# A change to a kernel

A Trainium2 kernel in Tile. Each change is traced through the code before it is run; then its result is given, and at the end why.

## The inputs

From the reference program:

~~~python
D_MODEL = 1024
BATCH = 1
SEQ = 256
DEPTH = 1
PLE_DIM = 256
D_CONF = D_MODEL // 2
D_SC = D_MODEL // 2
N_GROUPS_CONF = 8
N_GROUPS_SC = 8
CONF_KERNEL = 31
SC_KERNEL = 3
FFN_KERNEL = 3
D_FF = 2816
EPS = 1e-6
W_IN_COLS = 2 * D_CONF + 3 * D_SC + 2 * D_MODEL
HEAD_DIM = 64
SWA_Q_HEADS = 8
SWA_KV_HEADS = 2
SWA_GROUP = SWA_Q_HEADS // SWA_KV_HEADS
WINDOW = 128
DIFF_HEADS = 4
DIFF_V_DIM = 2 * HEAD_DIM
SWA_WIDTH = SWA_Q_HEADS * HEAD_DIM
DIFF_WIDTH = DIFF_HEADS * DIFF_V_DIM
MIX_WIDTH = SWA_WIDTH + DIFF_WIDTH
QA_COLS = SWA_Q_HEADS * HEAD_DIM
KA_COLS = SWA_KV_HEADS * HEAD_DIM
VA_COLS = SWA_KV_HEADS * HEAD_DIM
QB_COLS = DIFF_HEADS * 2 * HEAD_DIM
KB_COLS = DIFF_HEADS * 2 * HEAD_DIM
VB_COLS = DIFF_HEADS * DIFF_V_DIM
IN_COLS = QA_COLS + KA_COLS + VA_COLS + QB_COLS + KB_COLS + VB_COLS
Q_BLOCK = 128
D_FF_2 = 4 * D_MODEL
CONV_WIDTH = 3
_drawn_inputs = setup_inputs
def setup_inputs(seed=0):
    out = dict(first_inputs(seed))
    for name, value in second_inputs(seed + 1).items():
        if name != "x":
            out[name + "_2"] = value
    return out
def setup_inputs(seed=0):
    import zlib
    import numpy as np
    out = dict(_drawn_inputs(seed))
    spreads = {}
    factors = {'b_gate': 8.0,
     'ln_a_b': 4.768,
     'conv_f_b': 4.076,
     'g_ple': 5.335,
     'diff_lq1_2': 6.161,
     'diff_lk1_2': 5.218,
     'conv_b_2': 3.421,
     'diff_lq2_2': 64.0,
     'diff_lk2_2': 64.0}
    for name, (base, spread) in spreads.items():
        noise = np.random.default_rng([zlib.crc32(name.encode()), seed]).standard_normal(out[name].shape)
        drawn = base * np.exp(spread * noise) if base else spread * noise
        out[name] = __import__('jax').numpy.asarray(drawn.astype(out[name].dtype))
    for name, factor in factors.items():
        out[name] = (out[name] * factor).astype(out[name].dtype)
    return out
~~~

## The kernel

This version passes the check below. Parts that the changes do not touch are left out, as marked.

~~~python
import heapq
import math
from contextlib import ExitStack
import numpy as np
import concourse.bass as bass
import concourse.tile as tile
from concourse import mybir
from concourse._compat import with_exitstack
from concourse.masks import make_identity
F32 = mybir.dt.float32
F32R = mybir.dt.float32r
AF = mybir.ActivationFunctionType
ALU = mybir.AluOpType
AX = mybir.AxisListType
P = 128
T = 256
DM = 1024
EPS = 1e-6
NEG = -1.0e37
LAMBDA_INIT = 0.8 - 0.6 * math.exp(0.0)
GROUP = 8
def _alibi(n):
    def pow2(m):
        start = 2.0 ** (-8.0 / m)
        return [start ** (i + 1) for i in range(m)]
    if math.log2(n).is_integer():
        s = pow2(n)
    else:
        c = 2 ** int(math.floor(math.log2(n)))
        s = pow2(c) + pow2(2 * c)[0::2][: n - c]
    return [float(v) for v in np.array(sorted(s, reverse=True), dtype=np.float32)]
SLOPES = _alibi(12)
QA_PERM = [h * 64 + d for c in range(4) for h in (c, c + 4) for d in range(64)]
LAG1, LAG2 = 3, 5
def _blocks(name, ms, ks):
    return [(name, k, m) for k in ks for m in ms]
def _order():
# ... lines 38 to 46 left out
    for n, nk in (("w_ple", 2), ("w_b_out", 4), ("w_a_out", 4), ("w_o", 8)):
        for j in range(0, 8, 2):
            o[n, j] = _blocks(n, (j,), range(nk)) + _blocks(n, (j + 1,), range(nk))
            if n == "w_o" and j == 2:
                o[n, 0] = _blocks(n, range(4), r8)
                del o[n, 2]
    def ffn(up, down, n, lag, first, whole):
        o[up, 0] = _blocks(up, [m for j in range(first) for m in (j, n + j)], r8)
        for j in range(first, n):
            o[up, j] = _blocks(up, (j,), r8) + _blocks(up, (n + j,), r8)
            if j >= lag:
                o[down, j - lag] = _blocks(down, r8, (j - lag,))
        for k in range(n - lag, n):
            o[down, k] = _blocks(down, r8, (k,))
# ... lines 61 to 74 left out
ORDER = _order()
# ... lines 76 to 93 left out
GROUPS = _groups()
NBLK = sum(len(g) for g in GROUPS)
VECS = [
# ... lines 97 to 103 left out
VOFF = {}
# ... lines 105 to 108 left out
NV = _o
def _dist():
    q = np.arange(P)[:, None]
    k = np.arange(P)[None, :]
    diag = np.where(q >= k, q - k, -NEG).astype(np.float32)
    prev = (q + P - k).astype(np.float32)
    prev_w = np.where(q + P - k < 128, prev, -NEG).astype(np.float32)
    return np.ascontiguousarray(
        np.stack([np.concatenate([diag, prev_w, diag], 1), np.concatenate([diag, prev, diag], 1)], 1)
    )
ACT_SETS = (AF.Sigmoid, AF.Silu, AF.Gelu_apprx_tanh, AF.Exp)
LOG = []
def MARK(plan, key):
    LOG.append(("mark", str(key), plan.now, plan.clock["dve"], plan.clock["act"]))
class Plan:
    def __init__(self):
        self.clock = dict.fromkeys(("pe", "dve", "act", "pool", "dma"), 0.0)
        self.written, self.read = {}, {}
        self.now, self.heap, self.waiting, self.n, self.busy = 0.0, [], [], 0, False
        self.fill = {"dve": [], "act": []}
        self.table = None
    def at(self, tiles):
        return max([self.written.get(t.tensor.name, 0.0) for t in tiles], default=0.0)
    def op(self, eng, cost, outs, ins):
# ... lines 133 to 149 left out
    def spawn(self, gen):
        try:
            y = next(gen)
        except StopIteration:
            return
        if callable(y):
            self.waiting.append((y, gen))
        elif isinstance(y, str):
            self.fill[y].append(gen)
        else:
            self.n += 1
            at = self.now + y if isinstance(y, (int, float)) else self.at(y) - 0.15
            heapq.heappush(self.heap, (at, self.n, gen))
    def _ready(self):
        moved = True
        while moved:
            moved = False
            for i, (c, g) in enumerate(self.waiting):
                if c():
                    del self.waiting[i]
                    self.spawn(g)
                    moved = True
                    break
    def _idle(self, limit):
        for e, gens in self.fill.items():
            if gens and self.clock[e] < limit:
                return e
        return None
    def work(self, until=0.0):
        if self.busy:
            return
        self.busy = True
        self._ready()
        while True:
            limit = max(self.now, until)
            if self.heap and self.heap[0][0] <= limit:
                at, _, g = heapq.heappop(self.heap)
                self.now = max(self.now, at)
                self.spawn(g)
            else:
                e = self._idle(limit + 0.1)
                if e is None:
                    break
                self.now = max(self.now, min(until, self.clock[e]))
                self.spawn(self.fill[e].pop(0))
            self._ready()
        self.busy = False
    def until(self, cond):
        self.busy = True
        self._ready()
        while not cond():
            e = self._idle(self.heap[0][0] if self.heap else math.inf)
            if e is None:
                at, _, g = heapq.heappop(self.heap)
                self.now = max(self.now, at)
                self.spawn(g)
            else:
                self.now = max(self.now, self.clock[e])
                self.spawn(self.fill[e].pop(0))
            self._ready()
        self.busy = False
class Engine:
    def __init__(self, plan, name, eng):
        self.plan, self.name, self.eng = plan, name, eng
    def __getattr__(self, op):
        f = getattr(self.eng, op)
        def call(*args, **kw):
            r = f(*args, **kw)
            out = kw["out"] if "out" in kw else args[0]
            outs = [out] + [kw[k] for k in ("accum_out",) if k in kw]
            rest = list(args[0 if "out" in kw else 1 :]) + [kw[k] for k in kw if k not in ("out", "accum_out")]
            ins = [a for a in rest if hasattr(a, "tensor")]
            self.plan.op(self.name, self.cost(op, out, ins, args, kw), outs, ins)
            return r
        return call
# ... lines 225 to 254 left out
def block_kernel(ctx: ExitStack, tc: tile.TileContext, w, xT, pT, vec, dist, gpost, out):
    nc = tc.nc
    plan = Plan()
    V, S, G, TE, D = (
# ... lines 259 to 263 left out
    cpool = ctx.enter_context(tc.tile_pool(name="cpool", bufs=1))
    wpool = ctx.enter_context(tc.tile_pool(name="wpool", bufs=3))
    ap = ctx.enter_context(tc.tile_pool(name="ap", bufs=1))
    ps = ctx.enter_context(tc.tile_pool(name="ps", bufs=8, space=bass.MemoryType.PSUM))
    ctx.enter_context(tc.manual_schedule())
    uid = [0]
    def nm(s):
        uid[0] += 1
        return f"{s}{uid[0]}"
    class Bank:
        def __init__(self):
            self.t = ps.tile([P, 512], F32, tag="ps", name=nm("ps"))
            self.open = False
        def __getitem__(self, k):
            return self.t[k]
        def half(self, i):
            return self.t[:, i * T : (i + 1) * T]
        def pair(self):
            return self.t.rearrange("p (a t) -> p a t", a=2)
        def first(self):
            r = not self.open
            self.open = True
            return r
    NC = 79
    def cf():
        return ap.tile([P, T], F32, tag="c", name=nm("cf"), bufs=NC)
    def cr():
        return ap.tile([P, T], F32R, tag="c", name=nm("cr"), bufs=NC)
    def pair():
        return ap.tile([P, 2, T], F32, tag="pair", name=nm("pair"), bufs=10)
    def small(n, tag="small", bufs=12):
        return ap.tile([P, n], F32, tag=tag, name=nm(tag), bufs=bufs)
    raw, split = {}, {}
    offs = [0]
    for g in GROUPS:
        offs.append(offs[-1] + len(g))
    nload, nsplit, pos = [0], [0], [0, 0]
    LEAD, HL = 4, 6
    pool_lo = [0]
    def ring(tag, i, bufs, dtype):
        t = wpool.tile([P, GROUP * P], dtype, tag=tag, name=f"{tag}{i}", bufs=bufs)
        names[tag, i] = t.tensor.name
        old = names.pop((tag, i - bufs), None)
        plan.read[t.tensor.name] = plan.read.get(old, 0.0)
        return t
    names = {}
    POOL_LO, PL1, PL2, LIVE = 8, 0, 0, 4
    def load_to(g):
        while nload[0] <= min(g, len(GROUPS) - 1):
            i = nload[0]
            n = len(GROUPS[i])
            t = ring("raw", i, 4, F32)
            src = w[offs[i] * P * P : offs[i + 1] * P * P].rearrange("(p f) -> p f", p=P)
            D.dma_start(out=t[:, : n * P], in_=src)
            raw[i] = t
            nload[0] += 1
    def split_task(i):
# ... lines 321 to 323 left out
        hi = ring("hi", i, HL, F32R)
        S.copy(hi[:, :n], t[:, :n])
        yield [hi]
        lo = ring("lo", i, HL, F32R)
        e = G if pool_lo[0] and i % 8 < pool_lo[0] else V
        e.tensor_tensor(lo[:, :n], t[:, :n], hi[:, :n].bitcast(F32), op=ALU.subtract)
        split[i] = (hi, lo)
        if i >= 4:
            load_to(i + 4)
    def split_to(g):
        while nsplit[0] <= min(g, len(GROUPS) - 1):
            load_to(nsplit[0])
            plan.spawn(split_task(nsplit[0]))
            nsplit[0] += 1
    def block(b, n=1):
        g, i = pos
        if i == 0:
            split_to(g + LEAD)
            if g not in split:
                plan.until(lambda: g in split)
        assert GROUPS[g][i] == b, (GROUPS[g][i], b)
        hi, lo = split[g]
        r = (hi[:, i * P : (i + n) * P], lo[:, i * P : (i + n) * P])
        i += n
        if i == len(GROUPS[g]):
            split.pop(g)
            g, i = g + 1, 0
        pos[0], pos[1] = g, i
        return r
    def mmul(o, lhsT, rhs, first, last, cost=None):
        TE.matmul(o, lhsT=lhsT, rhs=rhs, start=first, stop=last, skip_group_check=True)
    def run(key, dst, xs, lastk, hook=None):
        MARK(plan, key)
        for n, b in enumerate(ORDER[key]):
            _, k, m = b
            if hook:
                hook(n, k)
            if xs[k] is None:
                plan.until(lambda: xs[k] is not None)
            wh, wl = block(b)
            xh, xl = xs[k]
            plan.work(plan.at((wh, wl, xh, xl)))
            bank, i = dst[m]
            o = bank.half(i)
            mmul(o, wh, xh, bank.first(), False)
            mmul(o, wh, xl, False, False)
            mmul(o, wl, xh, False, k == lastk)
    vt = cpool.tile([P, NV], F32, name="vt")
    gm = cpool.tile([P, 8], F32, name="gm")
    x = [cf() for _ in range(8)]
    D.dma_start(out=gm, in_=vec[:, VOFF["g_mix"] : VOFF["g_mix"] + 8])
    D.dma_start(out=x[0], in_=xT[0])
    load_to(2)
    D.dma_start(out=x[1], in_=xT[1])
    load_to(3)
    ident = cpool.tile([P, P], F32, name="ident")
    make_identity(nc, ident)
    ones = cpool.tile([P, P], F32, name="ones")
    G.memset(ones, 1.0)
    ones512 = cpool.tile([P, P], F32, name="ones512")
    G.memset(ones512, 1.0 / 512)
    means = {}
    for d in (1024, 512, 128):
        m = cpool.tile([P, 1], F32, name=f"mean{d}")
        G.memset(m, 1.0 / d)
        means[d] = m
    mh = cpool.tile([P, 8], F32, name="mh")
    G.memset(mh, -0.5)
    dt = cpool.tile([P, 2, 3 * P], F32, name="dt")
    def preload(func):
        S.activation(small(1, "pre", 1), mh[:, :1], func)
    pt = [None, None]
    def vec1(name, i):
        return vt[:, VOFF[name] + i : VOFF[name] + i + 1]
    def split_task2(src, store, i):
        hi, lo = cr(), cr()
        S.copy(hi, src)
        yield [hi]
        V.tensor_tensor(lo, src, hi.bitcast(F32), op=ALU.subtract)
        store[i] = hi, lo
    def lo_scaled(src, hi, scale, store, i, s=None):
        yield [hi]
        lo = cr()
        V.scalar_tensor_tensor(lo, src, scale, hi.bitcast(F32), op0=ALU.mult, op1=ALU.subtract)
        store[i] = hi, lo
        if s is not None:
            plan.spawn(s.later(src))
    class Sum:
        def __init__(self, n, eng=None):
            self.acc, self.left, self.eng = None, n, eng or G
        def add(self, t):
            if self.acc is None:
                self.acc = t
            else:
                n = cf()
                self.eng.tensor_tensor(n, self.acc, t, op=ALU.add)
                self.acc = n
            self.left -= 1
        def square(self, src, **kw):
            t = cf()
            S.activation(t, src, AF.Square, **kw)
            self.add(t)
        def later(self, src, **kw):
            yield "act"
            self.square(src, **kw)
        def done(self):
            return self.left == 0
        def mean(self, q, d, col=0):
            for h in range(2):
                TE.matmul(
                    q[:, col + h : col + h + 1], lhsT=self.acc[:, h * P : (h + 1) * P], rhs=means[d],
                    start=True, stop=True,
                )
    def rstd(src, n, add=None):
        v = small(n)
        V.tensor_scalar(v, src, EPS, None, op0=ALU.add)
        r = small(n)
        G.tensor_tensor(r, v, mh[:, :n], op=ALU.pow)
        return r
    def spread_mm(q, r2):
        for h in range(2):
            TE.matmul(
                q[:, h * P : (h + 1) * P], lhsT=r2[:, h : h + 1].to_broadcast([P, P]), rhs=ident,
                start=True, stop=True,
            )
    def norm_task(s, d, box, keep=True):
        yield s.done
        yield [s.acc]
        q = Bank()
        s.mean(q, d)
        yield [q.t]
        r = rstd(q[:, :2], 2)
        yield [r]
        spread_mm(q[:, T:], r)
        if keep:
            yield [q.t]
            o = cf()
            S.copy(o, q[:, T:])
            box[0] = o
        else:
            box[0] = q[:, T:]
    def need(box):
        if box[0] is None:
            plan.until(lambda: box[0] is not None)
        return box[0]
    def bc2(r):
        return r.unsqueeze(1).to_broadcast([P, 2, T])
    def evac_pair(q, r):
        u = pair()
        V.tensor_tensor(u, q.pair(), bc2(r), op=ALU.mult)
        return u
    s1, r1 = Sum(8), [None]
    xs = [None] * 8
    def take_x(c):
        hi, lo = cr(), cr()
        S.activation(hi, x[c], AF.Identity, scale=gm[:, c : c + 1])
        V.scalar_tensor_tensor(lo, x[c], gm[:, c : c + 1], hi.bitcast(F32), op0=ALU.mult, op1=ALU.subtract)
        xs[c] = (hi, lo)
        s1.square(x[c])
    plan.spawn(norm_task(s1, DM, r1))
    xn = [None] * 8
    def xn_task():
        yield lambda: r1[0] is not None
        yield [r1[0]]
        ts, hs = [], []
        for c in range(9):
            if c < 8:
                t = cf()
                V.scalar_tensor_tensor(t, x[c], gm[:, c : c + 1], r1[0], op0=ALU.mult, op1=ALU.mult)
                hi = cr()
                S.copy(hi, t)
                ts.append(t)
                hs.append(hi)
# ... lines 497 to 504 left out
    for g, cs in ((0, (2,)), (1, (3,)), (2, (4, 5)), (3, (6, 7))):
# ... lines 506 to 512 left out
    D.dma_start(out=vt, in_=vec)
    qs = [Bank() for _ in range(4)]
    def hook_a(n, k):
        if n % 8 in (2, 6):
            c = 2 * k + 2 + (n % 8 == 6)
            if c < 8:
                take_x(c)
# ... lines 520 to 523 left out
    D.dma_start(out=dt, in_=dist)
    for c in range(2):
        t = cf()
        D.dma_start(out=t, in_=pT[c])
        pt[c] = t
    def pt_task():
        yield 40.0
        for c in range(2):
            plan.spawn(split_task2(pt[c], pt, c))
    plan.spawn(pt_task())
    acc = [None] * 4
    lastconv = [False]
    def conv_task():
        r = need(r1)
        yield [qs[0].t]
        sg = []
        for c in range(4):
            t = cf()
            V.tensor_tensor(t, qs[c].half(1), r, op=ALU.mult)
            S.activation(t, t, AF.Sigmoid)
            sg.append(t)
        av = []
        for c in range(4):
            yield [sg[c]]
            V.tensor_tensor(sg[c], sg[c], r, op=ALU.mult)
            o = qs[c // 2].half(c % 2)
            V.tensor_tensor(o, qs[c].half(0), sg[c], op=ALU.mult)
            av.append(o)
        del sg
        for c in range(4):
            t = cf()
            S.activation(t, av[c], AF.Identity, scale=vec1("conv_a_w", 30 * 4 + c), bias=vec1("conv_a_b", c))
            acc[c] = t
        yield [acc[0]]
        for k in range(29, -1, -1):
            s = 30 - k
            for c in range(4):
                V.scalar_tensor_tensor(
                    acc[c][:, s:], av[c][:, : T - s], vec1("conv_a_w", k * 4 + c), acc[c][:, s:],
                    op0=ALU.mult, op1=ALU.add,
                )
                yield "dve"
        lastconv[0] = True
        pool_lo[0] = 0
    pool_lo[0] = POOL_LO
    plan.spawn(conv_task())
    gates = [None] * 16
    def gate_task(c, q):
        yield [q.t]
        if c < 4:
            u = evac_pair(q, need(r1))
            yield [u]
        for i in range(2):
            g = cf()
            S.activation(g, u[:, i, :] if c < 4 else q.half(i), AF.Sigmoid, bias=vec1("b_gate", c + i))
            gates[c + i] = g
    for c in range(0, 16, 2):
        q = Bank()
        run(("gate", c), {20 + c: (q, 0), 21 + c: (q, 1)}, xs if c < 4 else xn, 7)
        plan.spawn(gate_task(c, q))
    def conv3_first(src, wn, n, j, bn):
        t = cf()
        if bn is None:
            S.activation(t, src, AF.Identity, scale=vec1(wn, 2 * n + j))
        else:
            S.activation(t, src, AF.Identity, scale=vec1(wn, 2 * n + j), bias=vec1(bn, j))
        return t
    def conv3_rest(t, src, wn, n, j):
        for k in (1, 0):
            s = 2 - k
            V.scalar_tensor_tensor(
                t[:, s:], src[:, : T - s], vec1(wn, k * n + j), t[:, s:], op0=ALU.mult, op1=ALU.add
            )
    shl = [None] * 4
    def sc_task(c, q, qb):
        yield [q.t]
        m = cf()
        S.copy(m, q.half(1))
        yield [m]
        V.tensor_tensor(m, q.half(0), m, op=ALU.mult)
# ... lines 604 to 607 left out
        V.tensor_tensor(t, qb.half(0), t, op=ALU.mult)
        yield [t]
        hi, lo = cr(), cr()
        S.copy(hi, t)
        yield [hi]
        V.tensor_tensor(lo, t, hi.bitcast(F32), op=ALU.subtract)
        shl[c] = hi, lo
    ahl = [None] * 4
    def ln_task():
        yield lambda: lastconv[0]
        s = Sum(4, V)
        for c in range(4):
            s.add(acc[c])
        yield [s.acc]
        q = Bank()
        TE.matmul(q[:, :T], lhsT=ones512, rhs=s.acc, start=True, stop=True)
        yield [q.t]
        sv = Sum(4, V)
        ts = []
        for c in range(4):
            V.tensor_tensor(acc[c], acc[c], q[:, :T], op=ALU.subtract)
            t = cf()
            S.activation(t, acc[c], AF.Square)
            ts.append(t)
        for t in ts:
            sv.add(t)
        preload(AF.Silu)
        rl = [None]
        plan.spawn(norm_task(sv, 512, rl, False))
        yield lambda: rl[0] is not None
        yield [rl[0]]
        for c in range(4):
            V.tensor_tensor(acc[c], acc[c], rl[0], op=ALU.mult)
            S.activation(acc[c], acc[c], AF.Silu, scale=vec1("ln_a_g", c), bias=vec1("ln_a_b", c))
        for c in range(4):
            yield [acc[c]]
            plan.spawn(split_task2(acc[c], ahl, c))
    yb = [None] * 8
    def yb_task(j, q):
        yield [q.t]
        for i in range(2):
            t = cf()
            V.tensor_tensor(t, q.half(i), gates[8 + j + i], op=ALU.mult)
            yb[j + i] = t
# ... lines 652 to 657 left out
    def yp_task(j, q):
        yield [q.t]
        for i in range(2):
            t = cf()
            S.copy(t, q.half(i))
            yp[j + i] = t
    for j in range(0, 8, 2):
# ... lines 665 to 672 left out
    def mix_task(j, q):
        yield [q.t]
        for i in range(2):
            t = cf()
            V.tensor_tensor(t, q.half(i), gates[j + i], op=ALU.mult)
            V.tensor_tensor(t, t, yb[j + i], op=ALU.add)
            plan.spawn(split_task2(t, mix, j + i))
    for j in range(0, 8, 2):
        q = Bank()
        run(("w_a_out", j), {j: (q, 0), j + 1: (q, 1)}, ahl, 3)
        plan.spawn(mix_task(j, q))
    s2, r2 = Sum(8), [None]
    h2 = [None] * 8
    def res_task(j, q, s, h, g):
        yield [q.t]
        for i in range(2):
            t = cf()
            V.tensor_tensor(t, q.half(i), x[j + i], op=ALU.add)
            x[j + i] = t
            hi = cr()
            S.activation(hi, t, AF.Identity, scale=vec1(g, j + i))
            plan.spawn(lo_scaled(t, hi, vec1(g, j + i), h, j + i, s))
    plan.spawn(norm_task(s2, DM, r2))
    qs = [Bank(), Bank()]
    run(("w_o", 0), {m: (qs[m // 2], m % 2) for m in range(4)}, mix, 7)
    plan.spawn(res_task(0, qs[0], s2, h2, "g_ffn"))
    plan.spawn(res_task(2, qs[1], s2, h2, "g_ffn"))
    del qs
    for j in (4, 6):
        q = Bank()
        run(("w_o", j), {j: (q, 0), j + 1: (q, 1)}, mix, 7)
        plan.spawn(res_task(j, q, s2, h2, "g_ffn"))
    def ffn_first(up, first, n, h, evac, r):
        qs = [Bank() for _ in range(first)]
        dst = {}
        for j in range(first):
            dst[j], dst[n + j] = (qs[j], 0), (qs[j], 1)
        run((up, 0), dst, h, 7)
        need(r)
        for j in range(first):
            plan.spawn(evac(j, qs[j]))
    f = [None] * 22
    def f1_task(j, q):
        yield [q.t]
        u = evac_pair(q, r2[0])
        yield [u]
        c = conv3_first(u[:, 0, :], "conv_f_w", 22, j, "conv_f_b")
        yield [c]
        conv3_rest(c, u[:, 0, :], "conv_f_w", 22, j)
        yield [c]
        S.activation(c, c, AF.Gelu_apprx_tanh)
        yield [c]
        V.tensor_tensor(c, c, u[:, 1, :], op=ALU.mult)
        yield [c]
        hi, lo = cr(), cr()
        S.copy(hi, c)
        yield [hi]
        V.tensor_tensor(lo, c, hi.bitcast(F32), op=ALU.subtract)
        f[j] = hi, lo
    ffn_first("w_up", 2, 22, h2, f1_task, r2)
    down = [Bank() for _ in range(4)]
    ddst = {m: (down[m // 2], m % 2) for m in range(8)}
    for j in range(2, 22):
        q = Bank()
        run(("w_up", j), {j: (q, 0), 22 + j: (q, 1)}, h2, 7)
        plan.spawn(f1_task(j, q))
        if j >= LAG1:
            run(("w_down", j - LAG1), ddst, f, 21)
    for k in range(22 - LAG1, 22):
        run(("w_down", k), ddst, f, 21)
    pool_lo[0] = PL1
    s3, r3 = Sum(8), [None]
    h3 = [None] * 8
    plan.spawn(norm_task(s3, DM, r3))
    for j in range(0, 8, 2):
        plan.spawn(res_task(j, down[j // 2], s3, h3, "g_ple"))
    del down, ddst
    nsink = small(8, "nsink", 1)
    V.tensor_scalar(nsink, vt[:, VOFF["swa_sinks_2"] : VOFF["swa_sinks_2"] + 8], -1.0, None, op0=ALU.mult)
    gfp = small(8, "gfp", 1)
    V.tensor_tensor(
        gfp, vt[:, VOFF["g_final"] : VOFF["g_final"] + 8],
        vt[:, VOFF["attn_pre_g_2"] : VOFF["attn_pre_g_2"] + 8], op=ALU.mult,
    )
    gsq = ap.tile([P, 8, 2], F32, tag="gsq", name="gsq", bufs=1)
    V.memset(gsq, 1.0 / DM)
    for i in range(2):
        V.tensor_tensor(
            gsq[:, :, 1], gsq[:, :, 1], vt[:, VOFF["g_final"] : VOFF["g_final"] + 8], op=ALU.mult
        )
    q45, n45 = Bank(), [0]
    h4 = [None] * 8
    def ple_task(j, q):
        yield [q.t]
        u = evac_pair(q, r3[0])
        yield [u]
        ts = []
        for i in range(2):
            t = cf()
            S.activation(t, u[:, i, :], AF.Sigmoid)
            ts.append(t)
        if j == 6:
            preload(AF.Exp)
        hs = []
        for i in range(2):
            t = ts[i]
            yield [t]
            V.tensor_tensor(t, t, yp[j + i], op=ALU.mult)
            V.tensor_tensor(t, t, x[j + i], op=ALU.add)
            x[j + i] = t
            hi = cr()
            S.activation(hi, t, AF.Identity, scale=gfp[:, j + i : j + i + 1])
            hs.append(hi)
        for i in range(2):
            yield [hs[i]]
            lo = cr()
            V.scalar_tensor_tensor(
                lo, ts[i], gfp[:, j + i : j + i + 1], hs[i].bitcast(F32), op0=ALU.mult, op1=ALU.subtract
            )
            h4[j + i] = hs[i], lo
        for i in range(2):
            sq = cf()
            S.activation(sq, ts[i], AF.Square)
            yield [sq]
            n45[0] += 1
            for b in range(2):
                mmul(
                    q45[:, 2 * b : 2 * b + 2], sq[:, b * P : (b + 1) * P], gsq[:, j + i, :],
                    q45.first(), n45[0] == 8,
                )
    qs = [Bank(), Bank()]
    run(("w_ple_gate", 0), {m: (qs[m // 2], m % 2) for m in range(4)}, h3, 7)
    need(r3)
    plan.spawn(ple_task(0, qs[0]))
    plan.spawn(ple_task(2, qs[1]))
    del qs
    for j in (4, 6):
        q = Bank()
        run(("w_ple_gate", j), {j: (q, 0), j + 1: (q, 1)}, h3, 7)
        plan.spawn(ple_task(j, q))
    rqp = pair()
    r45 = small(2, "r45", 1)
    rx, rdone, vdone = [None], [False], [False]
    def r45_task():
        yield lambda: n45[0] == 8
        q = q45
        ms = q[:, :4].rearrange("p (b i) -> p i b", i=2)
        yield [q.t]
        r4 = rstd(ms[:, 0, :], 2)
        yield [r4]
        t = small(2)
        V.tensor_tensor(t, ms[:, 1, :], r4, op=ALU.mult)
        V.tensor_tensor(t, t, r4, op=ALU.mult)
        r5 = rstd(t, 2)
        spread_mm(q[:, T:], r4)
        yield [r5]
        V.tensor_tensor(r45, r4, r5, op=ALU.mult)
        yield [r45]
        spread_mm(q[:, :T], r45)
        t = cf()
        S.copy(t, q[:, T:])
# ... lines 834 to 847 left out
    def sc_tile(tag, bufs):
        return ap.tile([P, 3 * P], F32, tag=tag, name=nm(tag), bufs=bufs)
    live = [0]
    def softmax_task(qt, kt, p0, d, slope, sink, box):
        yield [qt, kt]
        yield lambda: live[0] < 6
# ... lines 854 to 881 left out
    def qk_evac(q, r, out_):
        yield lambda: rdone[0]
        yield [q.t, rqp]
        u = pair()
        V.tensor_tensor(u, q.pair(), r, op=ALU.mult)
        out_(u)
    def o1(u):
        qa[0], ka[0] = u[:, 0, :], u[:, 1, :]
    def o2(u):
        qa[1], qa[2] = u[:, 0, :], u[:, 1, :]
# ... lines 892 to 898 left out
    def qc_task(q):
        yield lambda: rdone[0]
        yield [q.t, rqp]
        t = cf()
        V.tensor_tensor(t, q.half(0), rqp[:, 0, :], op=ALU.mult)
        qa[3] = t
# ... lines 905 to 911 left out
        box = []
# ... lines 913 to 921 left out
    def swa_task():
# ... lines 923 to 929 left out
        for g in range(2):
            pts = []
            for b in range(3):
# ... lines 933 to 936 left out
                t = ap.tile([P, 512], F32, tag="pT", name=nm("pT"), bufs=4)
                S.copy(t, z.t)
                pts.append(t)
                del z
            for c in range(4):
                pw[g][c] = None
# ... lines 943 to 946 left out
            yield [pts[0]]
            TE.matmul(o0, lhsT=va0, rhs=pts[0], start=True, stop=True)
            yield [pts[1]]
            TE.matmul(o1, lhsT=va0, rhs=pts[1], start=True, stop=False)
            yield [pts[2]]
            TE.matmul(o1, lhsT=va1, rhs=pts[2], start=False, stop=True)
        red = cf()
        for b in range(2):
            yield [yo[b].t]
            sq = ap.tile([P, 512], F32, tag="pT", name=nm("pT"), bufs=4)
            S.activation(sq, yo[b].t, AF.Square)
            yield [sq]
            V.tensor_reduce(
                red[:, b * P : (b + 1) * P], sq.rearrange("p (c t) -> p t c", c=4), axis=AX.X, op=ALU.add
            )
        yield [red]
        q = Bank()
        for b in range(2):
            TE.matmul(q[:, b : b + 1], lhsT=red[:, b * P : (b + 1) * P], rhs=means[512], start=True, stop=True)
        yield [q.t]
        r = rstd(q[:, :2], 2)
        yield [r]
        spread_mm(q[:, T:], r)
        yield [q.t]
        rsw = cf()
        S.copy(rsw, q[:, T:])
        yield [rsw]
        for c in range(4):
            t = cf()
            for b in range(2):
                V.scalar_tensor_tensor(
                    t[:, b * P : (b + 1) * P], yo[b][:, c * P : (c + 1) * P], vec1("swa_out_g_2", c),
                    rsw[:, b * P : (b + 1) * P], op0=ALU.mult, op1=ALU.mult,
                )
            yield [t]
            hi, lo = cr(), cr()
            S.copy(hi, t)
            yield [hi]
            V.tensor_tensor(lo, t, hi.bitcast(F32), op=ALU.subtract)
# ... lines 986 to 989 left out
    for k in range(8):
        if h4[k] is None:
            plan.until(lambda: h4[k] is not None)
        MARK(plan, ("v", k))
        wh, wl = block(ORDER["v", k][0], 5)
        plan.work(plan.at((wh, wl) + h4[k]))
        for tt in range(2):
            plan.work()
            xh, xl = (z[:, tt * P : (tt + 1) * P] for z in h4[k])
            for i, (a, b) in enumerate(((0, 256), (256, 640))):
# ... lines 1000 to 1004 left out
    for tt in range(2):
        vv.append(cpool.tile([P, 640], F32, name=f"vv{tt}"))
    ee = small(2, "ee", 1)
    nlam = small(1, "nlam", 1)
    gsub = small(1, "gsub", 1)
# ... lines 1010 to 1012 left out
        for tt in range(2):
# ... lines 1014 to 1031 left out
    def diff_task(h, q):
        yield [q.t]
        u = pair()
        V.tensor_tensor(u, q.pair(), rqp, op=ALU.mult)
# ... lines 1036 to 1042 left out
        V.tensor_scalar(r1_, r1_, nlam, None, op0=ALU.mult)
        for b, sl in ((0, slice(0, P)), (1, slice(P, 3 * P))):
            V.tensor_scalar(t0[:, sl], t0[:, sl], r0_[:, b : b + 1], None, op0=ALU.mult)
            V.scalar_tensor_tensor(t0[:, sl], t1[:, sl], r1_[:, b : b + 1], t0[:, sl], op0=ALU.mult, op1=ALU.add)
        yield [t0]
        z = Bank()
        for b in range(3):
            TE.transpose(z[:, b * P : (b + 1) * P], t0[:, b * P : (b + 1) * P], ident)
        live[0] -= 2
        yield [z.t]
        pd = sc_tile("pn", 8)
        S.copy(pd, z[:, : 3 * P])
        del z
        yield [pd]
        o = Bank()
        c0 = 128 + h * P
        TE.matmul(o[:, :T], lhsT=vv[0][:, c0 : c0 + P], rhs=pd[:, :T], start=True, stop=False)
        TE.matmul(o[:, P:T], lhsT=vv[1][:, c0 : c0 + P], rhs=pd[:, T:], start=False, stop=True)
        yield [o.t]
        y = cf()
        S.copy(y, o[:, :T])
        yield [y]
        sq = cf()
        V.tensor_tensor(sq, o[:, :T], y, op=ALU.mult)
        V.tensor_scalar(sq, sq, 3.4e38, None, op0=ALU.min)
        del o
        yield [sq]
        q = Bank()
        for b in range(2):
            TE.matmul(q[:, b : b + 1], lhsT=sq[:, b * P : (b + 1) * P], rhs=means[128], start=True, stop=True)
        yield [q.t]
        fin = small(2)
        r = rstd(q[:, :2], 2)
        V.tensor_scalar(fin, q[:, :2], 2.65e36, None, op0=ALU.is_lt)
        yield [r]
        V.tensor_tensor(r, r, fin, op=ALU.mult)
        yield [r]
        spread_mm(q[:, T:], r)
        yield [q.t]
        V.scalar_tensor_tensor(y, y, gsub, q[:, T:], op0=ALU.mult, op1=ALU.mult)
        yield [y]
        hi, lo = cr(), cr()
        S.copy(hi, y)
        yield [hi]
        V.tensor_tensor(lo, y, hi.bitcast(F32), op=ALU.subtract)
        mix[4 + h] = hi, lo
        MARK(plan, ("diff mix", h))
    for h in range(4):
        q = Bank()
        run(("qk", h), {6 + h: (q, 0), 10 + h: (q, 1)}, h4, 7)
        plan.spawn(diff_task(h, q))
        del q
    ob = [Bank() for _ in range(4)]
    odst = {m: (ob[m // 2], m % 2) for m in range(8)}
    for k in range(8):
        run(("w_out_2", k), odst, mix, 7)
    pool_lo[0] = 0
    s7, r7 = Sum(8), [None]
    h7 = [None] * 8
    xt = [[None, None], [None, None]]
    gp = []
    og = []
    acc6 = None
    for p in range(4):
        sq = ap.tile([P, 512], F32, tag="pT", name=nm("pT"), bufs=4)
        S.activation(sq, ob[p].t, AF.Square)
        if p == 3:
            break
        t = cf()
        V.tensor_tensor(t, sq[:, :T], sq[:, T:], op=ALU.add)
        if acc6 is not None:
            V.tensor_tensor(t, t, acc6, op=ALU.add)
        acc6 = t
    q6 = Bank()
    for h in range(2):
        for n, a in enumerate((acc6[:, h * P :], sq[:, h * P :], sq[:, T + h * P :])):
            TE.matmul(q6[:, h : h + 1], lhsT=a[:, :P], rhs=means[DM], start=n == 0, stop=n == 2)
    for p in range(4):
        u = pair()
        for i in range(2):
            S.activation(u[:, i, :], ob[p].half(i), AF.Identity, scale=vec1("attn_post_g_2", 2 * p + i))
        og.append(u)
    spread_mm(q6[:, T:], rstd(q6[:, :2], 2))
    plan.spawn(norm_task(s7, DM, r7))
    def x5_task():
        for j in range(8):
            t = og[j // 2][:, j % 2, :]
            V.tensor_tensor(t, t, q6[:, T:], op=ALU.mult)
            n = cf()
            V.tensor_tensor(n, t, x[j], op=ALU.add)
            x[j] = n
            hi = cr()
            S.activation(hi, n, AF.Identity, scale=vec1("ffn_pre_g_2", j))
            plan.spawn(lo_scaled(n, hi, vec1("ffn_pre_g_2", j), h7, j, s7))
            yield 0.3
    def xt_task():
        for p in range(4):
            yield lambda: h7[2 * p + 1] is not None
            yield [x[2 * p + 1]]
            z = Bank()
            for i in range(2):
                for b in range(2):
                    TE.transpose(z[:, b * T + i * P : b * T + (i + 1) * P], x[2 * p + i][:, b * P : (b + 1) * P], ident)
            yield [z.t]
            for b in range(2):
                if xt[b][p // 2] is None:
                    xt[b][p // 2] = pair()
                S.copy(xt[b][p // 2][:, p % 2, :], z.half(b))
            del z
    plan.spawn(x5_task())
    del ob, odst
    f = [None] * 32
    def f2_task(j, q):
        yield [q.t]
        u = evac_pair(q, r7[0])
        yield [u]
        c = conv3_first(u[:, 0, :], "conv_w_2", 64, j, "conv_b_2")
        d = conv3_first(u[:, 1, :], "conv_w_2", 64, 32 + j, "conv_b_2")
        yield [c]
        conv3_rest(c, u[:, 0, :], "conv_w_2", 64, j)
        S.activation(c, c, AF.Gelu_apprx_tanh)
        yield [d]
        conv3_rest(d, u[:, 1, :], "conv_w_2", 64, 32 + j)
        yield [c]
        V.tensor_tensor(c, c, d, op=ALU.mult)
        yield [c]
        hi, lo = cr(), cr()
        S.copy(hi, c)
        yield [hi]
        V.tensor_tensor(lo, c, hi.bitcast(F32), op=ALU.subtract)
        f[j] = hi, lo
    ffn_first("w_up_2", 4, 32, h7, f2_task, r7)
    plan.spawn(xt_task())
    down = [[Bank() for _ in range(2)] for _ in range(2)]
    def run_down(k):
        if f[k] is None:
            plan.until(lambda: f[k] is not None)
        wh, wl = block(ORDER["w_down_2", k][0], 8)
        fh, fl = f[k]
        f[k] = ()
        plan.work(plan.at((wh, wl, fh, fl)))
        for tt in range(2):
            plan.work()
            a, b = (z[:, tt * P : (tt + 1) * P] for z in (fh, fl))
            for i in range(2):
                o = down[tt][i].t
                cs = slice(i * 512, (i + 1) * 512)
                mmul(o, a, wh[:, cs], k == 0, False)
                mmul(o, a, wl[:, cs], False, False)
                mmul(o, b, wh[:, cs], False, k == 31)
    for i in range(2):
        t = pair().rearrange("p a t -> p (a t)")
        D.dma_start(out=t, in_=gpost[:, i * 512 : (i + 1) * 512])
        gp.append(t)
    for j in range(4, 32):
        q = Bank()
        run(("w_up_2", j), {j: (q, 0), 32 + j: (q, 1)}, h7, 7)
        plan.spawn(f2_task(j, q))
        del q
        if j >= LAG2:
            run_down(j - LAG2)
    for k in range(32 - LAG2, 32):
        run_down(k)
    for tt in range(2):
        sm = small(2)
        for i in range(2):
            t = ap.tile([P, 512], F32, tag="pT", name=nm("pT"), bufs=4)
            S.activation(t, down[tt][i].t, AF.Square, accum_out=sm[:, i : i + 1])
        ogs = []
        for i in range(2):
            t = pair()
            t = t.rearrange("p a t -> p (a t)")
            V.tensor_tensor(t, down[tt][i].t, gp[i], op=ALU.mult)
            ogs.append(t)
        m = small(1)
        V.tensor_tensor(m, sm[:, :1], sm[:, 1:], op=ALU.add)
        V.tensor_scalar(m, m, 1.0 / DM, EPS, op0=ALU.mult, op1=ALU.add)
        r = small(1)
        G.tensor_tensor(r, m, mh[:, :1], op=ALU.pow)
        for i in range(2):
            t = ap.tile([P, 512], F32, tag="pT", name=nm("pT"), bufs=4)
            V.scalar_tensor_tensor(t, ogs[i], r, xt[tt][i].rearrange("p a t -> p (a t)"), op0=ALU.mult, op1=ALU.add)
            D.dma_start(out=out[tt * P : (tt + 1) * P, i * 512 : (i + 1) * 512], in_=t)
def _feat(a):
    a = np.asarray(a, np.float32).reshape(-1, P)
    return a.T
def _host(inputs):
    a = {k: np.asarray(v) for k, v in inputs.items()}
    mats = {k: a[k].reshape(a[k].shape[-2:]) for k in a if k.startswith("w_")}
# ... lines 1232 to 1237 left out
    for g in GROUPS:
        n = len(g)
        v = w[o : o + n * P * P].reshape(P, n, P)
        for i, (name, k, j) in enumerate(g):
            v[:, i, :] = mats[name][k * P : (k + 1) * P, j * P : (j + 1) * P]
        o += n * P * P
# ... lines 1244 to 1253 left out
    pT = np.ascontiguousarray(a["p"].reshape(T, 2, P).transpose(1, 2, 0))
    gpost = np.ascontiguousarray(np.broadcast_to(a["ffn_post_g_2"].reshape(1, DM), (P, DM)))
    return {"w": w, "xT": xT, "pT": pT, "vec": vec, "dist": _dist(), "gpost": gpost}
def kernel(**inputs):
# ... lines 1258 to 1261 left out
    args = [
        nc.dram_tensor(f"{k}_in", list(v.shape), mybir.dt.from_np(v.dtype), kind="ExternalInput").ap()
        for k, v in arrays.items()
    ]
    out = nc.dram_tensor("out_0", [T, DM], F32, kind="ExternalOutput").ap()
# ... lines 1267 to 1272 left out
~~~

## The check

Each version is built for the chip and then run in the instruction-level simulator with its race detector on. The run must end, and the outputs must be finite and agree with the reference within bounds. A version can fail by a data race, a semaphore race, a deadlock, NaN or inf, wrong values, a read of memory that it has not written, or a refusal by the build. The simulator fills memory that was never written with NaN and refuses most reads of bytes that still belong to an earlier tile. Tile gives a tile its slot at its first write; tiles of one tag take their slots in the order in which the code first writes them, while other ready work may be reordered; a deadlock over slots is found when the kernel is built.

## Change 1, to the kernel above

~~~diff
--- before.py
+++ after.py
@@ -307,6 +307,7 @@
         plan.read[t.tensor.name] = plan.read.get(old, 0.0)
         return t
     names = {}
+    EARLY, LAST2 = 4, 4
     POOL_LO, PL1, PL2, LIVE = 8, 0, 0, 4
     def load_to(g):
         while nload[0] <= min(g, len(GROUPS) - 1):
@@ -428,12 +429,14 @@
             self.square(src, **kw)
         def done(self):
             return self.left == 0
-        def mean(self, q, d, col=0):
-            for h in range(2):
-                TE.matmul(
-                    q[:, col + h : col + h + 1], lhsT=self.acc[:, h * P : (h + 1) * P], rhs=means[d],
-                    start=True, stop=True,
-                )
+    def mean_mm(q, t, d, start=True, stop=True):
+        mmul(q, means[d].to_broadcast([P, P]), t, start, stop)
+    def rstd_row(q):
+        v = cf()
+        V.tensor_scalar(v, q, EPS, None, op0=ALU.add)
+        r = cf()
+        G.tensor_tensor(r, v, mh[:, :1].to_broadcast([P, T]), op=ALU.pow)
+        return r
     def rstd(src, n, add=None):
         v = small(n)
         V.tensor_scalar(v, src, EPS, None, op0=ALU.add)
@@ -446,26 +449,15 @@
                 q[:, h * P : (h + 1) * P], lhsT=r2[:, h : h + 1].to_broadcast([P, P]), rhs=ident,
                 start=True, stop=True,
             )
-    def norm_task(s, d, box, keep=True):
+    def norm_task(s, d, box):
         yield s.done
         yield [s.acc]
         q = Bank()
-        s.mean(q, d)
+        mean_mm(q[:, :T], s.acc, d)
         yield [q.t]
-        r = rstd(q[:, :2], 2)
+        r = rstd_row(q[:, :T])
         yield [r]
-        spread_mm(q[:, T:], r)
-        if keep:
-            yield [q.t]
-            o = cf()
-            S.copy(o, q[:, T:])
-            box[0] = o
-        else:
-            box[0] = q[:, T:]
-    def need(box):
-        if box[0] is None:
-            plan.until(lambda: box[0] is not None)
-        return box[0]
+        box[0] = r
     def bc2(r):
         return r.unsqueeze(1).to_broadcast([P, 2, T])
     def evac_pair(q, r):
@@ -534,7 +526,8 @@
     acc = [None] * 4
     lastconv = [False]
     def conv_task():
-        r = need(r1)
+        yield lambda: r1[0] is not None
+        r = r1[0]
         yield [qs[0].t]
         sg = []
         for c in range(4):
@@ -571,7 +564,8 @@
     def gate_task(c, q):
         yield [q.t]
         if c < 4:
-            u = evac_pair(q, need(r1))
+            yield lambda: r1[0] is not None
+            u = evac_pair(q, r1[0])
             yield [u]
         for i in range(2):
             g = cf()
@@ -633,7 +627,7 @@
             sv.add(t)
         preload(AF.Silu)
         rl = [None]
-        plan.spawn(norm_task(sv, 512, rl, False))
+        plan.spawn(norm_task(sv, 512, rl))
         yield lambda: rl[0] is not None
         yield [rl[0]]
         for c in range(4):
@@ -702,18 +696,18 @@
         q = Bank()
         run(("w_o", j), {j: (q, 0), j + 1: (q, 1)}, mix, 7)
         plan.spawn(res_task(j, q, s2, h2, "g_ffn"))
-    def ffn_first(up, first, n, h, evac, r):
+    def ffn_first(up, first, n, h, evac):
         qs = [Bank() for _ in range(first)]
         dst = {}
         for j in range(first):
             dst[j], dst[n + j] = (qs[j], 0), (qs[j], 1)
         run((up, 0), dst, h, 7)
-        need(r)
         for j in range(first):
             plan.spawn(evac(j, qs[j]))
     f = [None] * 22
     def f1_task(j, q):
-        yield [q.t]
+        yield lambda: r2[0] is not None
+        yield [q.t, r2[0]]
         u = evac_pair(q, r2[0])
         yield [u]
         c = conv3_first(u[:, 0, :], "conv_f_w", 22, j, "conv_f_b")
@@ -729,7 +723,7 @@
         yield [hi]
         V.tensor_tensor(lo, c, hi.bitcast(F32), op=ALU.subtract)
         f[j] = hi, lo
-    ffn_first("w_up", 2, 22, h2, f1_task, r2)
+    ffn_first("w_up", 2, 22, h2, f1_task)
     down = [Bank() for _ in range(4)]
     ddst = {m: (down[m // 2], m % 2) for m in range(8)}
     for j in range(2, 22):
@@ -763,7 +757,8 @@
     q45, n45 = Bank(), [0]
     h4 = [None] * 8
     def ple_task(j, q):
-        yield [q.t]
+        yield lambda: r3[0] is not None
+        yield [q.t, r3[0]]
         u = evac_pair(q, r3[0])
         yield [u]
         ts = []
@@ -802,7 +797,6 @@
                 )
     qs = [Bank(), Bank()]
     run(("w_ple_gate", 0), {m: (qs[m // 2], m % 2) for m in range(4)}, h3, 7)
-    need(r3)
     plan.spawn(ple_task(0, qs[0]))
     plan.spawn(ple_task(2, qs[1]))
     del qs
@@ -961,15 +955,9 @@
             )
         yield [red]
         q = Bank()
-        for b in range(2):
-            TE.matmul(q[:, b : b + 1], lhsT=red[:, b * P : (b + 1) * P], rhs=means[512], start=True, stop=True)
+        mean_mm(q[:, :T], red, 512)
         yield [q.t]
-        r = rstd(q[:, :2], 2)
-        yield [r]
-        spread_mm(q[:, T:], r)
-        yield [q.t]
-        rsw = cf()
-        S.copy(rsw, q[:, T:])
+        rsw = rstd_row(q[:, :T])
         yield [rsw]
         for c in range(4):
             t = cf()
@@ -1068,18 +1056,13 @@
         del o
         yield [sq]
         q = Bank()
-        for b in range(2):
-            TE.matmul(q[:, b : b + 1], lhsT=sq[:, b * P : (b + 1) * P], rhs=means[128], start=True, stop=True)
+        mean_mm(q[:, :T], sq, 128)
         yield [q.t]
-        fin = small(2)
-        r = rstd(q[:, :2], 2)
-        V.tensor_scalar(fin, q[:, :2], 2.65e36, None, op0=ALU.is_lt)
+        r = rstd_row(q[:, :T])
         yield [r]
-        V.tensor_tensor(r, r, fin, op=ALU.mult)
+        V.scalar_tensor_tensor(r, q[:, :T], 2.65e36, r, op0=ALU.is_lt, op1=ALU.mult)
         yield [r]
-        spread_mm(q[:, T:], r)
-        yield [q.t]
-        V.scalar_tensor_tensor(y, y, gsub, q[:, T:], op0=ALU.mult, op1=ALU.mult)
+        V.scalar_tensor_tensor(y, y, gsub, r, op0=ALU.mult, op1=ALU.mult)
         yield [y]
         hi, lo = cr(), cr()
         S.copy(hi, y)
@@ -1102,39 +1085,37 @@
     xt = [[None, None], [None, None]]
     gp = []
     og = []
-    acc6 = None
+    q6 = Bank()
+    t = None
     for p in range(4):
         sq = ap.tile([P, 512], F32, tag="pT", name=nm("pT"), bufs=4)
         S.activation(sq, ob[p].t, AF.Square)
-        if p == 3:
-            break
-        t = cf()
-        V.tensor_tensor(t, sq[:, :T], sq[:, T:], op=ALU.add)
-        if acc6 is not None:
-            V.tensor_tensor(t, t, acc6, op=ALU.add)
-        acc6 = t
-    q6 = Bank()
-    for h in range(2):
-        for n, a in enumerate((acc6[:, h * P :], sq[:, h * P :], sq[:, T + h * P :])):
-            TE.matmul(q6[:, h : h + 1], lhsT=a[:, :P], rhs=means[DM], start=n == 0, stop=n == 2)
+        if p < 3:
+            a, t = t, cf()
+            V.tensor_tensor(t, sq[:, :T], sq[:, T:], op=ALU.add)
+            if p:
+                V.tensor_tensor(t, t, a, op=ALU.add)
+    mean_mm(q6[:, :T], t, DM, True, False)
+    mean_mm(q6[:, :T], sq[:, :T], DM, False, False)
+    mean_mm(q6[:, :T], sq[:, T:], DM, False, True)
     for p in range(4):
         u = pair()
         for i in range(2):
             S.activation(u[:, i, :], ob[p].half(i), AF.Identity, scale=vec1("attn_post_g_2", 2 * p + i))
         og.append(u)
-    spread_mm(q6[:, T:], rstd(q6[:, :2], 2))
+    r6 = rstd_row(q6[:, :T])
     plan.spawn(norm_task(s7, DM, r7))
     def x5_task():
         for j in range(8):
             t = og[j // 2][:, j % 2, :]
-            V.tensor_tensor(t, t, q6[:, T:], op=ALU.mult)
+            V.tensor_tensor(t, t, r6, op=ALU.mult)
             n = cf()
             V.tensor_tensor(n, t, x[j], op=ALU.add)
             x[j] = n
             hi = cr()
             S.activation(hi, n, AF.Identity, scale=vec1("ffn_pre_g_2", j))
             plan.spawn(lo_scaled(n, hi, vec1("ffn_pre_g_2", j), h7, j, s7))
-            yield 0.3
+            yield "dve"
     def xt_task():
         for p in range(4):
             yield lambda: h7[2 * p + 1] is not None
@@ -1153,7 +1134,8 @@
     del ob, odst
     f = [None] * 32
     def f2_task(j, q):
-        yield [q.t]
+        yield lambda: r7[0] is not None
+        yield [q.t, r7[0]]
         u = evac_pair(q, r7[0])
         yield [u]
         c = conv3_first(u[:, 0, :], "conv_w_2", 64, j, "conv_b_2")
@@ -1171,25 +1153,54 @@
         yield [hi]
         V.tensor_tensor(lo, c, hi.bitcast(F32), op=ALU.subtract)
         f[j] = hi, lo
-    ffn_first("w_up_2", 4, 32, h7, f2_task, r7)
+    ffn_first("w_up_2", 4, 32, h7, f2_task)
     plan.spawn(xt_task())
     down = [[Bank() for _ in range(2)] for _ in range(2)]
+    def run_half(tt, k, wh, wl, fh, fl, banks=(0, 1)):
+        plan.work(plan.at((wh, wl, fh, fl)))
+        a, b = (z[:, tt * P : (tt + 1) * P] for z in (fh, fl))
+        for i in banks:
+            o = down[tt][i].t
+            cs = slice(i * 512, (i + 1) * 512)
+            mmul(o, a, wh[:, cs], k == 0, False)
+            mmul(o, a, wl[:, cs], False, False)
+            mmul(o, b, wh[:, cs], False, k == 31)
     def run_down(k):
         if f[k] is None:
             plan.until(lambda: f[k] is not None)
-        wh, wl = block(ORDER["w_down_2", k][0], 8)
-        fh, fl = f[k]
+        ops = block(ORDER["w_down_2", k][0], 8) + f[k]
         f[k] = ()
-        plan.work(plan.at((wh, wl, fh, fl)))
         for tt in range(2):
-            plan.work()
-            a, b = (z[:, tt * P : (tt + 1) * P] for z in (fh, fl))
-            for i in range(2):
-                o = down[tt][i].t
-                cs = slice(i * 512, (i + 1) * 512)
-                mmul(o, a, wh[:, cs], k == 0, False)
-                mmul(o, a, wl[:, cs], False, False)
-                mmul(o, b, wh[:, cs], False, k == 31)
+            run_half(tt, k, *ops)
+    ended = [0, 0, 0]
+    def last_task(tt):
+        sm = small(2)
+        ogs = [pair().rearrange("p a t -> p (a t)") for i in range(2)]
+        for i in range(2):
+            yield lambda: ended[1 + tt] > i
+            t = ap.tile([P, 512], F32, tag="pT", name=nm("pT"), bufs=4)
+            S.activation(t, down[tt][i].t, AF.Square, accum_out=sm[:, i : i + 1])
+            if i == 0:
+                V.tensor_tensor(ogs[i], down[tt][i].t, gp[i], op=ALU.mult)
+        yield [sm]
+        m = small(1)
+        V.tensor_tensor(m, sm[:, :1], sm[:, 1:], op=ALU.add)
+        V.tensor_scalar(m, m, 1.0 / DM, EPS, op0=ALU.mult, op1=ALU.add)
+        V.tensor_tensor(ogs[1], down[tt][1].t, gp[1], op=ALU.mult)
+        r = small(1)
+        G.tensor_tensor(r, m, mh[:, :1], op=ALU.pow)
+        yield [r]
+        for i in range(2):
+            t = ap.tile([P, 512], F32, tag="pT", name=nm("pT"), bufs=4)
+            xi = xt[tt][i].rearrange("p a t -> p (a t)")
+            n = 2 if tt and i else 1
+            for c in range(n):
+                cs = slice(c * 512 // n, (c + 1) * 512 // n)
+                V.scalar_tensor_tensor(t[:, cs], ogs[i][:, cs], r, xi[:, cs], op0=ALU.mult, op1=ALU.add)
+                D.dma_start(
+                    out=out[tt * P : (tt + 1) * P, i * 512 + cs.start : i * 512 + cs.stop], in_=t[:, cs]
+                )
+        ended[0] += 1
     for i in range(2):
         t = pair().rearrange("p a t -> p (a t)")
         D.dma_start(out=t, in_=gpost[:, i * 512 : (i + 1) * 512])
@@ -1201,28 +1212,20 @@
         del q
         if j >= LAG2:
             run_down(j - LAG2)
-    for k in range(32 - LAG2, 32):
+    for k in range(32 - LAG2, 32 - LAST2):
         run_down(k)
+    ws = []
+    for k in range(32 - LAST2, 32):
+        if f[k] is None:
+            plan.until(lambda: f[k] is not None)
+        ws.append(block(ORDER["w_down_2", k][0], 8) + f[k])
     for tt in range(2):
-        sm = small(2)
-        for i in range(2):
-            t = ap.tile([P, 512], F32, tag="pT", name=nm("pT"), bufs=4)
-            S.activation(t, down[tt][i].t, AF.Square, accum_out=sm[:, i : i + 1])
-        ogs = []
-        for i in range(2):
-            t = pair()
-            t = t.rearrange("p a t -> p (a t)")
-            V.tensor_tensor(t, down[tt][i].t, gp[i], op=ALU.mult)
-            ogs.append(t)
-        m = small(1)
-        V.tensor_tensor(m, sm[:, :1], sm[:, 1:], op=ALU.add)
-        V.tensor_scalar(m, m, 1.0 / DM, EPS, op0=ALU.mult, op1=ALU.add)
-        r = small(1)
-        G.tensor_tensor(r, m, mh[:, :1], op=ALU.pow)
-        for i in range(2):
-            t = ap.tile([P, 512], F32, tag="pT", name=nm("pT"), bufs=4)
-            V.scalar_tensor_tensor(t, ogs[i], r, xt[tt][i].rearrange("p a t -> p (a t)"), op0=ALU.mult, op1=ALU.add)
-            D.dma_start(out=out[tt * P : (tt + 1) * P, i * 512 : (i + 1) * 512], in_=t)
+        plan.spawn(last_task(tt))
+        for i in range(2):
+            for n in range(LAST2):
+                run_half(tt, 32 - LAST2 + n, *ws[n], banks=(i,))
+            ended[1 + tt] += 1
+    plan.until(lambda: ended[0] == 2)
 def _feat(a):
     a = np.asarray(a, np.float32).reshape(-1, P)
     return a.T
~~~

### Trace

1. The hunks in order.
   - `EARLY, LAST2 = 4, 4`: new constants; `EARLY` has no printed use.
   - `Sum.mean` becomes `mean_mm`; `rstd_row` is new, with two `cf()` tiles (tag "c", 79 slots).
   - `norm_task`: one [P,256] product in columns 0..255 of a bank; the box now holds SBUF; `need` is removed.
   - `conv_task`, `gate_task`: a generator wait for `r1`. The `ln_task` call loses `False`.
   - `ffn_first`, `f1_task`, `f2_task`, `ple_task`: the norm wait moves into the tasks.
   - swa and diff norms: row form, no spreading matmul.
   - `q6`: three accumulating products, then `r6`; `x5_task` yields "dve".
   - Tail: `run_half`, `ws` over the last four k, `last_task`, final `until`.

2. `mmul(q, means[d].to_broadcast([P, P]), t, ...)`. Is the operand legal? lhsT is a [128,1] fp32 column with step 0 to 128 columns, the form `spread_mm` gives with `r2[:, h : h + 1].to_broadcast([P, P])`. rhs is [128,256] fp32, and the output is 1 KiB of a 2 KiB bank. Since out = lhsT.T @ rhs, out[m,t] = sum over p of t[p,t]/d, for all m. That is the token mean already spread over partitions.

3. `rstd_row`: VectorE reads PSUM [P,256], adds EPS and writes an SBUF tile. GpSimd then computes pow from SBUF `v` and `mh[:, :1]` broadcast to [P,T]. The Trainium skill says GpSimd cannot touch PSUM, and here it does not. `mh` is memset to -0.5 over all eight columns before any norm. Both tiles are written before they are read, and columns 256..511 of the bank are not read in these norms.

4. Shapes of the users: `bc2(r)` unsqueezes a [P,256] tile, as it did the copied tile. `acc[c]` times `rl[0]` is [P,256] by [P,256], now from SBUF. `red` is [P,256] by token, because the reduce goes over c, so `rsw` has one value per token. All agree.

5. Diff norm: `V.scalar_tensor_tensor(r, q[:, :T], 2.65e36, r, op0=ALU.is_lt, op1=ALU.mult)` gives (q < 2.65e36) * r, with one PSUM tensor and one SBUF tensor. VectorE may take at most one tensor from PSUM, so this is legal. In-place, same-index use of `r` is elementwise. A clamped element contributes 3.4e38/128 = 2.656e36, above the limit, so r becomes 0 for that token as before. A column of the product depends only on its own token, so one huge token cannot reach another. `y*gsub*r` has the same factors.

6. `q6`: p=0 gives t = s0; p=1 has a = t0, t = s1 + t0; p=2 adds s2; p=3 leaves t and keeps `sq`. The matmuls carry (start, stop) = (True, False), (False, False), (False, True) on the same 256 columns. The first clears the bits over the bank and the rest accumulate. No other group is in that bank. `r6` exists before `x5_task` is spawned.

7. Removed `need(r1)`: can the banks run out in emission order? Unevacuated at worst: conv `qs` 4, gate 0, gate 2, norm bank, so 7. Gate 4 uses `xn`, whose `None` entries send `run` into `plan.until`, and `xn_task` waits for `r1`. So the norm is emitted before gate 4's first matmul, which makes 8 banks at most. `conv_task` reads the enclosing name `qs`, printed as first rebound before `w_o`. `w_a_out` needs `ahl`, which needs `lastconv`, so the conv is long over.

8. First FFN: unevacuated before `w_down` 0 are qs 2, q of j=2, q of j=3 and the norm bank, so 5. `w_down` 0 has `f[0]` None, hence `until`, which drives `r2`, the evacuation and the conv. Only then are the 4 down banks first written. Ple: 2 + 1 + 1 + norm + q45 = 6, and the `h4` loop drives `r3`.

9. Second FFN banks: qs 4, norm, q4, q5, one z from `xt_task`: 8 at most before `f[0]` is demanded. That fits even if `r7` is late.

10. Pair slots there (10): xt 4, gp 2, leaving 4 for `u`. Could a fifth `u` be written on VectorE before the conv that frees the first? The old code also evacuated four together, j=0..3. A fifth needs `r7` to be emitted after the whole run of j=4, which is 16 blocks × 3 = 48 matmuls of 256 columns. At 256/2.4 GHz, about 107 ns each, that is about 5 µs. From the last `h7` pair, 8 blocks × 3 = 24 matmuls of the first run come before j=4 begins, about 2.6 µs more. In that time one square, one add, one product, one eps add and one pow must be placed. That looks sufficient, but `cost` is left out, so this margin is not proved. It stays as a risk.

11. `x5_task` with `yield "dve"`: is it ever stranded? `run` on `h7` calls `until`, which takes a fill generator when its clock is below the heap's first time, and otherwise pops the heap; an empty heap makes the limit infinite. It proceeds. The `og` pairs end with j=7, before `r7` can exist, so they do not add to step 10.

12. Weight rings at the end: `ws` holds the blocks of k=28..31, four groups if each k is one group of 8 (`_groups` is left out). HL is 6. The last group's tile takes a slot freed by a group six back, whose matmuls precede k=28 in emission. No later group is requested, because `split_to` caps at the last. The eight held `f` tiles of tag "c" face no new "c" demand after f[31].

13. Accumulation in the tail: for tt=0, bank 0 gets k=28,29,30,31, then bank 1 gets the same, then tt=1. Each bank still gets 32 k with three products each: k=0 starts, k=31 stops. `block(...) + f[k]` is a 4-tuple matching `wh, wl, fh, fl`. `f[k]` is not emptied for these, and `run_down` covers only k=27 of the tail.

14. `last_task`: `ended[1 + tt] > i` with i=0 passes after bank 0 is finished, and i=1 after bank 1. Increments come after emission of the last matmul, so each reader is traced behind its writer. While PE fills bank 1, ACT and VectorE read bank 0, another bank. ACT Square and the VectorE multiply share bank 0, where Tile serializes same-bank accesses of two engines. `sm` columns 0 and 1 are both written before `m`. `ogs[1]` is written before its read. `i` and `tt` are generator locals, so the lambdas see the right values.

15. Pair slots at the end: gp 2 + xt 4 + ogs 2 + 2 = 10 of 10, all `u` tiles having finished for f[31]. It fits exactly even if tt=1 starts before tt=0's stores. pT has 4 slots: Square outputs have no readers, and stored tiles release after their DMA. `n` = 2 only for tt=1, i=1: columns 0..255 and 256..511, output columns 512..767 and 768..1023. Every output element is written once. `plan.until(ended[0] == 2)` emits both tasks to their end.

16. `need` is gone; whether a left-out part (`sc_task`, `r45_task` and others) names it cannot be read here. All printed uses are replaced. `rstd` and `spread_mm` remain for `r45_task`.

17. Weighing: no fault follows from the printed lines. The riskiest new points are the pair pool (10 of 10 at the tail, closed by the count in step 15) and the late evacuation after `r7` (step 10, closed only by timing). If one failed, it would be a slot deadlock at build. The forecast is a pass.

Verdict before the run: it passes the check (chance of passing: 77 in 100).

### Result

The version deadlocked.

~~~text
DeadlockException: Deadlock detected!
Tile raw179_7057 (needed by I-7058, InstDMACopy from kernel.py::217) is waiting for a slot of tag 'raw' of pool 'wpool' (bufs=4); all of that tag's slots are held by raw175_6826, raw176_6886, raw177_6914, raw178_6944.
Tile pair732_6978 (needed by I-6979, InstTensorTensor from kernel.py::217) is waiting for a slot of tag 'pair' of pool 'ap' (bufs=10); all of that tag's slots are held by pair716_6812, pair717_6814, pair720_6831, pair721_6833, pair724_6853, pair725_6855, pair728_6970, pair729_6972, pair730_6974, pair731_6976.
If the tiles on a line above must be live at the same time, raise bufs= for their tag or give some of them another tag.
  line 1270, in kernel: with tile.TileContext(nc) as tc:
~~~

## Trying a fix

Step 10: pair732 is the fifth `u`. Likely gp and xt hold pair716, 717, 720, 721, 724 and 725, and j=0..3 hold 728 to 731. VectorE stalls at I-6979 before freeing them; raw179 waits behind. This repair caps live `u` at four, by count.

~~~diff
--- before.py
+++ after.py
@@ -1134,6 +1134,8 @@
     del ob, odst
     f = [None] * 32
+    ulive = [0]
     def f2_task(j, q):
-        yield lambda: r7[0] is not None
+        yield lambda: r7[0] is not None and ulive[0] < 4
+        ulive[0] += 1
         yield [q.t, r7[0]]
         u = evac_pair(q, r7[0])
@@ -1146,4 +1148,5 @@
         yield [d]
         conv3_rest(d, u[:, 1, :], "conv_w_2", 64, 32 + j)
+        ulive[0] -= 1
         yield [c]
         V.tensor_tensor(c, c, d, op=ALU.mult)
~~~

Four `u` tiles, four xt and two gp make 10. A fifth task is admitted only after the last reader of an earlier `u` is emitted, so its slot wait points backwards in the queues. The new risk is that q4 or q5 keeps its bank longer: four down banks, q4, q5, q6 and one z still make 8. The tail, which fills all 10 pairs and was never reached, could hide a second fault. Chance of passing: 83 in 100.

The patched version passed the check.

The pass confirms that capping `u` at four clears both reported waits, and the full tail pool held too. It does not show which tiles held the other six slots, or how late `r7` came; the patched version was not run on a chip. The patch cures the fault. Its cost is in order: `ulive` counts a task from its admission, before its evacuation is emitted, so a parked q can keep its bank while a `pair` slot is still free.

## Why change 1 failed

A tile waits at its first write until a slot of its tag is free, so under `tc.manual_schedule()`, as here, where each engine issues its instructions in the order written, the only read that can free a slot must not sit behind that write, either on the same in-order engine or through something that engine does later. Here the last reads of `u` and the write of the next `u` are both on VectorE. The unchanged kernel called `need(r)` before spawning j = 0 to 3. That placed the norm before the run for j = 4, and those four could evacuate and start their convolutions while that run was still being emitted.

On a chip. The build stops while the instructions are being ordered, so no program exists and nothing reaches a chip.

The trace in hindsight. Step 10 reached the exact place. It asked "Could a fifth `u` be written on VectorE before the conv that frees the first?", and then accepted "That looks sufficient" from an estimate of about 7.7 µs.

It listed one square, one add, one product, one eps add and one pow, but gave none of them a cost, and the pow is now [P,T] wide. `r7` also becomes visible only after `yield [r]`, which waits for about the planned completion of that pow, not its emission. The step's "A fifth needs `r7` to be emitted after the whole run of j=4" is also too strong: the freeing convolutions are emitted only after further waits on `u`, `c` and `d`, so an `r7` that comes late within that run could be enough.

The safer test was structural. The diff deletes `need(r)`, the only printed line that forces the norm before j = 4, and nothing printed in the failing version keeps the tasks that evacuate together to four: `f[0]` is first demanded only after j = 5 has been spawned, so up to six can be parked. Step 17 named this point and the slot deadlock it would cause, but still forecast a pass on an order that no line enforced.

Step 9 allowed for a late `r7` on banks but did not carry that case to the pair pool. Step 15's full pool at the tail was not the fault: the patched version leaves the tail as it was and passes.

To carry over. When a forced wait before spawning tasks becomes a wait inside each task, count how many can wake together and compare their first writes, plus long-lived tiles, with the tag's slots. If the freeing reads can fall behind those writes on one in-order engine, look for a line that bounds the count or forces the freeing reads to be emitted first; a time estimate is neither.
